# A change to a kernel

A Trainium2 kernel in raw Bass. Each change is traced through the code before it is run; then its result is given, and at the end why.

## The inputs

From the reference program:

~~~python
D_MODEL = 1024
BATCH = 1
SEQ = 2048
DEPTH = 1
DEC_BATCH = 8
DEC_SEQ = 16
PAST_LEN = 1024
CHUNK = 64
N_META = 16
Q_BLOCK = 128
H_A = 8
DH_A = 64
H_I = 4
D_IDX = 64
TOPK_MAX = 256
H_B = 4
DH_B = 64
DV_B = 2 * DH_B
D_MIX = H_A * DH_A + H_B * DV_B
D_FF = 4 * D_MODEL
SPLITS = (H_A * DH_A, DH_A, DH_A, H_I * D_IDX, D_IDX, H_I, H_B * 2 * DH_B, H_B * 2 * DH_B, H_B * DV_B)
D_IN = H_A * DH_A + 2 * DH_A + H_I * D_IDX + D_IDX + H_I + 2 * H_B * 2 * DH_B + H_B * DV_B
EPS = 1e-6
kernel_name = "hybrid_dsa_diffattn_streaming_step"
_drawn_inputs = setup_inputs
def setup_inputs(seed: int = 0) -> dict:
    key = jax.random.key(seed)
    ks = jax.random.split(key, 24)
    f32 = jnp.float32
    nrm = lambda k, s, sc: jax.random.normal(k, s, f32) * sc
    return {
        'x_prompt': nrm(ks[0], (BATCH, SEQ, D_MODEL), 1.0),
        'x_sample': nrm(ks[1], (DEC_BATCH, DEC_SEQ, D_MODEL), 1.0),
        'cache_a_k': nrm(ks[2], (DEPTH, DEC_BATCH, PAST_LEN, DH_A), 1.0),
        'cache_a_v': nrm(ks[3], (DEPTH, DEC_BATCH, PAST_LEN, DH_A), 1.0),
        'cache_a_idx_k': nrm(ks[4], (DEPTH, DEC_BATCH, PAST_LEN, D_IDX), 1.0),
        'cache_b_k': nrm(ks[5], (DEPTH, DEC_BATCH, PAST_LEN, H_B, 2, DH_B), 1.0),
        'cache_b_v': nrm(ks[6], (DEPTH, DEC_BATCH, PAST_LEN, H_B, DV_B), 1.0),
        'meta_tokens': nrm(ks[7], (N_META, D_MODEL), 1.0),
        'attn_norm_g': 1.0 + nrm(ks[8], (DEPTH, D_MODEL), 0.02),
        'w_in': nrm(ks[9], (DEPTH, D_MODEL, D_IN), D_MODEL ** -0.5),
        'idx_k_norm_g': 1.0 + nrm(ks[10], (DEPTH, D_IDX), 0.02),
        'idx_k_norm_b': nrm(ks[11], (DEPTH, D_IDX), 0.02),
        'lambda_q1': nrm(ks[12], (DEPTH, DH_B), 0.1),
        'lambda_k1': nrm(ks[13], (DEPTH, DH_B), 0.1),
        'lambda_q2': nrm(ks[14], (DEPTH, DH_B), 0.1),
        'lambda_k2': nrm(ks[15], (DEPTH, DH_B), 0.1),
        'subln_g': 1.0 + nrm(ks[16], (DEPTH, DV_B), 0.02),
        'w_o': nrm(ks[17], (DEPTH, D_MIX, D_MODEL), D_MIX ** -0.5),
        'mlp_norm_g': 1.0 + nrm(ks[18], (DEPTH, D_MODEL), 0.02),
        'w_up': nrm(ks[19], (DEPTH, D_MODEL, D_FF), D_MODEL ** -0.5),
        'w_down': nrm(ks[20], (DEPTH, D_FF, D_MODEL), D_FF ** -0.5),
        'final_norm_g': 1.0 + nrm(ks[21], (D_MODEL,), 0.02),
    }
def setup_inputs(seed=0):
    import zlib
    import numpy as np
    out = dict(_drawn_inputs(seed))
    spreads = {}
    factors = {'lambda_q2': 8.0,
     'subln_g': 5.308,
     'mlp_norm_g': 3.489,
     'final_norm_g': 7.623,
     'idx_k_norm_b': 2.766}
    for name, (base, spread) in spreads.items():
        noise = np.random.default_rng([zlib.crc32(name.encode()), seed]).standard_normal(out[name].shape)
        drawn = base * np.exp(spread * noise) if base else spread * noise
        out[name] = __import__('jax').numpy.asarray(drawn.astype(out[name].dtype))
    for name, factor in factors.items():
        out[name] = (out[name] * factor).astype(out[name].dtype)
    return out
~~~

## The kernel

This version passes the check below. Parts that the changes do not touch are left out, as marked.

~~~python
from contextlib import ExitStack
from dataclasses import dataclass
import numpy as np
import concourse.bass as bass
from concourse import mybir
F32 = mybir.dt.float32
F32R = mybir.dt.float32r
ALU = mybir.AluOpType
ACT = mybir.ActivationFunctionType
AX = mybir.AxisListType
ds = bass.ds
P = 128
D_MODEL, D_FF = 1024, 4096
N_META, SEQ, CHUNK = 16, 2048, 64
DEC_BATCH, DEC_SEQ, PAST = 8, 16, 1024
TOPK = 256
H_A, H_I, H_B, DH, DV_B = 8, 4, 4, 64, 128
EPS = 1e-6
LAM_INIT = 0.2
PT = SEQ // P
NT = PT + 1
ROWS = N_META + NT * P
PKEYS = N_META + SEQ
SKEYS = PAST + DEC_SEQ
DC = D_MODEL // P
KM = 2 + 2 * H_B
# ... lines 27 to 31 left out
QBLK = QM // 2
# ... lines 33 to 35 left out
HALF = PT // 2
# ... lines 37 to 43 left out
def project_keys(nc, xT, x, w, gain, ident, kn_gb, z_out, t_out, rinv):
# ... lines 45 to 49 left out
    NG = len(tgroups)
# ... lines 51 to 54 left out
    with ExitStack() as ctx:
        def sb(name, shape, dt=F32):
            return ctx.enter_context(nc.sbuf_tensor(tag + name, shape, dt))
        def sem(name):
            sems.append(nc.alloc_semaphore(tag + name))
            return sems[-1]
# ... lines 61 to 186 left out
        def _(pe):
            flat = stack[:, :, :, :].rearrange("p a b c -> p (a b c)")
            def products(n, par, b):
                a, size = banks[b]
                rows = rows_of(n)
                if after(n, 1):
                    pe.wait_ge(s_z, n * NB + (b + 1 - NB))
                for c in range(DC):
                    mm = chunk(n, par, b, c)
                mm.then_inc(s_acc, 1)
# ... lines 197 to 352 left out
def project_queries(nc, xT, w, gain, scale, rinv, kT, kv, qT, qS, scores, bounds, rows):
    TG = 512
    L = 1024
# ... lines 356 to 362 left out
    halves = [-(-n // L) for n in n_of]
    tiles = [t for a, size in GROUPS[:-1] for t in range(a // P, (a + size) // P) if t > 0]
# ... lines 365 to 374 left out
    with ExitStack() as ctx:
        def sb(name, shape, dt=F32):
            return ctx.enter_context(nc.sbuf_tensor("q" + name, shape, dt))
        def sem(name):
            sems.append(nc.alloc_semaphore("q" + name))
            return sems[-1]
# ... lines 381 to 426 left out
        TURNS = (1, 4, 7)
# ... lines 428 to 446 left out
        def _(sp):
# ... lines 448 to 478 left out
            def store(s):
# ... lines 480 to 631 left out
        def _(dve):
# ... lines 633 to 643 left out
            def add_scores(u):
# ... lines 645 to 656 left out
                else:
                    dve.wait_ge(s_ia, u + 1 - halves[t])
# ... lines 659 to 730 left out
def select_step(dve, s_sel, base, k, S, D, table, junk, v, powers, widths, n, given=None, by_sign=lambda h: False,
                at=None):
# ... lines 733 to 810 left out
def picking_plan(sections, act_tiles, act_rows, dve_tiles, dve_rows, lag, early=0):
    act_plan, dve_plan, order = [], [], []
    act_i = act_h = dve_i = dve_h = 0
    bisected, closed = {("early", i): -1 for i in range(early)}, {}
    closing, mask_free = None, 0
    for s, (turns, slots) in enumerate(sections):
# ... lines 817 to 826 left out
        for _ in range(slots):
            if closing is None and mask_free <= s:
                ready = [key for key in bisected if key not in closed and (key[0] == "dve" or bisected[key] < s)]
                if ready:
                    closing = (min(ready, key=lambda key: (bisected[key], key)), 0)
                    order.append(closing[0])
            if closing is not None:
                (kind, i), part = closing
                dve.append((kind, i, "close", part))
                closing = ((kind, i), part + 1)
                if part + 1 == len(CLOSE_PARTS):
                    closed[kind, i] = s
                    closing, mask_free = None, s + lag
# ... lines 840 to 893 left out
def closing_plan(sections, turns, early, lag):
    act_plan, dve_plan, order = [], [], []
    turns = list(turns)
    bisected, closed = {("early", i): -1 for i in range(early)}, {}
    closing, mask_free = None, 0
    for s, (count, slots) in enumerate(sections):
# ... lines 900 to 905 left out
        for _ in range(slots):
            if closing is None and mask_free <= s:
                ready = [key for key in bisected if key not in closed and bisected[key] < s]
                if ready:
                    closing = (min(ready, key=lambda key: (bisected[key], key)), 0)
                    order.append(closing[0])
            if closing is not None:
                (kind, i), part = closing
                dve.append((kind, i, part))
                closing = ((kind, i), part + 1)
                if part + 1 == len(CLOSE_PARTS):
                    closed[kind, i] = s
                    closing, mask_free = None, s + lag
# ... lines 919 to 921 left out
def act_bisect(act, chain, i, h, powers, bounds):
# ... lines 923 to 926 left out
    if h == 0:
        act.wait_ge(chain.s_load[r], 16 * (i // len(chain.S) + 1))
        act.activation(widths[:, :], powers[:, :], ACT.Copy, scale=bounds[:, t:t + 1]).then_inc(chain.s_pick, 1)
    act.wait_ge(chain.s_pick, base + count_step(h, 1))
    act.activation(chain.junk[:, 0:n], chain.row(i), ACT.Sign, bias=mid if h else 0.0, scale=-1.0,
                   accum_out=cnt).then_inc(chain.s_pick, 1)
    if h == HALVINGS - 1:
        return
    act.wait_ge(chain.s_pick, base + count_step(h, 1) + 1)
    act.activation(step, cnt, ACT.Sign, bias=chain.limits[:, t:t + 1], scale=-1.0).then_inc(chain.s_pick, 1)
    act.wait_ge(chain.s_pick, base + count_step(h, 1) + 2)
    if h == 0:
        act.activation(mid, step, ACT.Copy, scale=widths[:, 1:2]).then_inc(chain.s_pick, 1)
    else:
        act.activation(mid, step, ACT.Identity, bias=mid, scale=widths[:, h + 1:h + 2]).then_inc(chain.s_pick, 1)
def dve_bisect(dve, chain, i, h, powers, bounds):
    n, t, r = chain.keys(i), chain.tiles[i], i % len(chain.S)
    if h == 0:
        dve.wait_ge(chain.s_load[r], 16 * (i // len(chain.S) + 1))
        if i > 0:
            dve.wait_ge(chain.s_pick, i * BISECT)
    first = 0 if h == 0 else count_step(h, 1)
# ... lines 949 to 963 stand in the diff
        select_step(dve, s_close, 0, 0, chain.row(i), D[:, 0:n], None, None, chain.v[r], None, chain.widths[r][:, :],
                    n, None, lambda h: by_sign, count_step(HALVINGS - 1, SEL_FIRST) + 1 + k)
def load_row(engine, chain, i, scores):
    t, n = chain.tiles[i], chain.keys(i)
    engine.dma_start(chain.row(i), scores[t * P:(t + 1) * P, 0:n]).then_inc(chain.s_load[i % len(chain.S)], 16)
def hand_over(engine, chain, i, D, s_close, s_store, closed, scores, masks):
    t, n = chain.tiles[i], chain.keys(i)
    engine.wait_ge(s_close, (closed + 1) * CLOSE)
    engine.dma_start(masks[t * P:(t + 1) * P, 0:n], D[:, 0:n]).then_inc(s_store, 16)
    if i + len(chain.S) < len(chain.tiles):
        load_row(engine, chain, i + len(chain.S), scores)
# ... lines 975 to 1002 left out
class Floor:
    def __init__(self, nc, base):
        self.nc, self.base, self.next, self.top, self.at = nc, base, 0, 0, {}
    def place(self, name, shape, dt=F32):
# ... lines 1007 to 1009 left out
        self.next += size
        self.top = max(self.top, self.next)
# ... lines 1012 to 1021 stand in the diff
    blk = [t + 2 for t in tiles]
    nearest = [P * (PT - 1 - t) for t in tiles]
    masked = [t > 0 for t in tiles]
    first_masked = 0 if masked[0] else 1
    halves = [-(-n // L) for n in n_of]
    groups = [-(-b // 4) for b in blk]
    KEYS = n_of[-1]
    XW = blk[-1] * P
    VG = groups[-1]
    NG = TN * JOBS
    SLOPE = SLOPE_A + [s for s in SLOPE_B for _ in range(2)]
    def applied(g):
        return g % JOBS < H_A or g % 2 == 1
    if True:
        def sb(name, shape, dt=F32):
            return floor.place(tag + name, shape, dt)
        def sem(name):
            return new_sem(tag + name)
        FAR = nearest[-1]
        K = sb("K", [P, KM - 1, KEYS], F32R)
        QA = [sb(f"QA{i}", [P, H_A, 2, P], F32R) for i in range(QR)]
        DA = [sb(f"DA{i}", [P, KEYS]) for i in range(2)]
        V = sb("V", [P, blk[-1], VCOLS])
        X = [sb(f"X{i}", [P, XW]) for i in range(XB)]
        QB = [sb(f"QB{i}", [P, 2 * H_B, 2, P], F32R) for i in range(QR)]
        DT = sb("DT", [P, PKEYS - FAR])
# ... lines 1048 to 1055 stand in the diff
        mx = sb("mx", [P, 4, 4])
        sm = sb("sm", [P, 4])
        ri = sb("ri", [P, 4])
# ... lines 1059 to 1061 left out
        LG = psum("LG", [P, 2, L])
        TP = [psum(f"TP{i}", [P, 4, P]) for i in range(2)]
        PV = [psum(f"PV{i}", [P, 512]) for i in range(2)]
        s_c = sem("s_c")
        s_ka = [sem(f"s_ka{t}") for t in range(TN)]
# ... lines 1067 to 1095 left out
        s_ft = sem("s_ft")
        s_fc = sem("s_fc")
        s_fs = sem("s_fs")
# ... lines 1099 to 1114 left out
        def bank_users():
            banks, bank_use = [], {}
# ... lines 1117 to 1134 left out
        bank_of, bank_use = bank_users()
        def run_sync(sp):
            def keys(t):
                a = n_of[t] - P if t else 0
                sp.dma_start(K[:, 0:1, a:n_of[t]].bitcast(F32), kT[:, 0:1, a:n_of[t]]).then_inc(s_ka[t], 16)
            def map_keys(t):
                a = n_of[t] - P if t else 0
                sp.dma_start(K[:, 1:KM - 1, a:n_of[t]].bitcast(F32), kT[:, 2:KM, a:n_of[t]]).then_inc(s_kb[t], 16)
            def queries(dst, t, first, maps, done):
                load_queries(sp, dst[t % QR][:, :, :, :].bitcast(F32), qT, first, maps // 2, T0 + t, done[t % QR])
            def values(c):
                a, b = 4 * c, min(4 * c + 4, blk[-1])
                sp.dma_start(V[:, a:b, :], kv[a * P:b * P, KCOLS:KV].rearrange("(b p) v -> p b v", p=P))\
# ... lines 1148 to 1154 stand in the diff
                    sp.dma_start(QA[0][copy * DH:(copy + 1) * DH, :, :, :].bitcast(F32)
                                 .rearrange("d (h b) u q -> d h b (u q)", h=2)[:, :, part, :],
                                 qT[T0, :, part, :, :].rearrange("(h d) b u q -> d h b (u q)", h=2)).then_inc(done, 16)
                if part == first:
                    keys(0)
                    sp.dma_start(DT[:, nearest[0] - FAR:PKEYS - FAR], dist[:, nearest[0]:PKEYS]).then_inc(s_d0, 16)
            for dst, src in ((idn[:, :], ident), (DT[:, 0:nearest[0] - FAR], dist[:, FAR:nearest[0]]), (lam4, lambdas),
                             (gB[:, :], sub_g)):
                sp.dma_start(dst, src).then_inc(s_c, 16)
            for c in range(groups[0]):
# ... lines 1165 to 1185 left out
            sp.wait_ge(s_fs, 16 * TN)
# ... lines 1187 to 1222 left out
        def run_tensor(pe):
# ... lines 1224 to 1230 left out
            def logits_until(count):
                for g in range(used["logits"], min(count, NG)):
                    logits(g)
                used["logits"] = max(used["logits"], min(count, NG))
            def logits(g):
# ... lines 1236 to 1238 left out
                if m == 0:
                    pe.wait_ge(s_ka[t], 16)
# ... lines 1241 to 1260 left out
            def apply_pair(g):
# ... lines 1262 to 1270 left out
                def products(k):
                    if m == 0:
                        pe.wait_ge(s_v[k], 16)
                    if k == 0 and g >= 4:
                        pe.wait_ge(s_out, outputs_before(g - 2))
                    pe.wait_ge(s_pt, place(g + 1, k) + 1)
                    last = min(4 * k + 4, blk[t]) - 1
                    for j in range(4 * k, last + 1):
                        for r in range(2):
                            mm = pe.matmul(pv[r * DH:(r + 1) * DH, 0:P], V[:, j, 0:DH],
                                           PTr[place(g + r, k) % RING][:, j - 4 * k, :],
                                           start=(j == 0), stop=(j == blk[t] - 1), tile_position=(0, r * DH))
                            if j == last:
                                mm.then_inc(s_pvg, 1)
                for h in (g, g + 1):
                    transposes(h, 0)
                logits_until(g + 4)
                if groups[t] == 1 and m > 0:
                    fold(g - 2)
                for k in range(1, groups[t]):
                    for h in (g, g + 1):
# ... lines 1292 to 1300 stand in the diff
                a = DH + (m - H_A) // 2 * DV_B
                pv = PV[g // 2 % 2]
                def transposes(k):
                    bank = free_bank()
                    for j in range(4 * k, min(4 * k + 4, blk[t])):
                        tr = pe.transpose(bank[:, j - 4 * k, :], X[g % XB][:, j * P:(j + 1) * P], idn[:, :])
                    tr.then_inc(s_tr, 1)
                def products(k):
                    n = place(g, k)
                    if k == 0:
                        pe.wait_ge(s_out, outputs_before(g - 3))
                    pe.wait_ge(s_pt, n + 1)
                    for j in range(4 * k, min(4 * k + 4, blk[t])):
                        mm = pe.matmul(pv[:, 0:DV_B], PTr[n % RING][:, j - 4 * k, :], V[:, j, a:a + DV_B],
                                       start=(j == 0), stop=(j == blk[t] - 1))
                    mm.then_inc(s_pvg, 1)
                transposes(0)
                if m == H_A + 1:
                    fold(g - 3)
# ... lines 1320 to 1325 stand in the diff
                pe.wait_ge(s_fo, t + 1)
                for k in range(2):
                    bank = free_bank()
                    for j in range(4):
                        c = 4 * k + j
                        tr = pe.transpose(bank[:, j, :], O[t % 2][:, c * P:(c + 1) * P], idn[:, :])
                    tr.then_inc(s_ft, 1)
            pe.wait_ge(s_x0, 1)
            for i in range(WARM):
                pe.matmul(PV[0][:, :], X[0][:, 0:P], X[0][:, 0:512], start=True, stop=True)
            logits_until(FIRST - 1)
            pe.wait_ge(s_c, 64)
            for g in range(NG):
                t = g // JOBS
                if g % JOBS == 2 and t > 0:
                    finish(t - 1)
                if g % JOBS >= H_A:
# ... lines 1343 to 1349 stand in the diff
            finish(TN - 1)
        def run_scalar(act):
            def softmax(g):
                t = g // JOBS
                act.wait_ge(s_lx, halves_before(g + 1))
                if g >= 4:
                    act.wait_ge(s_ri, (g - 4) // 2 + 1)
                    if (g - 4) % JOBS >= H_A:
                        act.wait_ge(s_cf, combined_before(g - 3 + g % 2))
                k = halves[t] - 1
                act.activation(X[g % XB][:, 0:n_of[t]], X[g % XB][:, 0:n_of[t]], ACT.Exp,
                               bias=mx[:, g % 4, k:k + 1], scale=-1.0,
                               accum_out=sm[:, g % 4:g % 4 + 1]).then_inc(s_ex, 1)
            def copy(g, k):
# ... lines 1364 to 1367 left out
                if n >= RING:
                    act.wait_ge(s_pvg, n - RING + 1)
                act.activation(PTr[n % RING][:, 0:size, :], TP[bank_use[("p", n)] % 2][:, 0:size, :],
# ... lines 1371 to 1396 stand in the diff
            act.wait_ge(s_lam, 2)
            act.activation(lv[:, 2:4], lv[:, 0:2], ACT.Exp).then_inc(s_lam, 1)
            for g in range(NG):
# ... lines 1400 to 1409 left out
        def run_vector(dve):
            for i in range(XB):
                dve.memset(X[i][:, :], 0.0).then_inc(s_x0, 1)
            dve.wait_ge(s_x0, XB)
            def take(g):
# ... lines 1415 to 1417 left out
                if g >= XB:
                    if applied(g - XB):
                        dve.wait_ge(s_tr, turned(g - XB))
                    else:
                        dve.wait_ge(s_cb, combined_before(g - XB + 1))
# ... lines 1423 to 1425 left out
                for k in range(halves[t]):
                    h = halves_before(g) + k
                    a, b = k * L, min(n, k * L + L)
                    D = DA[t % 2][:, a:b] if picked else DT[:, nearest[t] - FAR + a:nearest[t] - FAR + b]
# ... lines 1430 to 1436 left out
            def invert_sums(g):
                i = g % 4
                dve.wait_ge(s_ex, g + 2)
                if g >= 4:
                    dve.wait_ge(s_out, outputs_before(g - 2))
                dve.reciprocal(ri[:, i:i + 2], sm[:, i:i + 2]).then_inc(s_ri, 1)
            def combine(g):
                n = n_of[g // JOBS]
                i, j = g % 4, combined_before(g)
                c = cf[:, j % 2:j % 2 + 1]
                dve.wait_ge(s_ri, g // 2 + 1)
                dve.tensor_scalar(c, sm[:, i:i + 1], lv[:, 5:6], ri[:, i + 1:i + 2], ALU.mult, ALU.mult)\
                    .then_inc(s_cf, 1)
                dve.wait_ge(s_cf, j + 1)
                x = X[(g + 1) % XB][:, 0:n]
                dve.scalar_tensor_tensor(x, x, c, X[g % XB][:, 0:n], ALU.mult, ALU.add).then_inc(s_cb, 1)
# ... lines 1453 to 1460 left out
            def output(g):
# ... lines 1462 to 1464 left out
                    i, a, size, b = g % 4, m * DH, DH, P + m % 2 * DH
                    dve.wait_ge(s_fold, folds_before(g - g % 2) + 1)
                else:
# ... lines 1468 to 1474 stand in the diff
                dve.wait_ge(s_out, outputs_before((t + 1) * JOBS))
                if t > 0:
# ... lines 1477 to 1479 left out
                for h in range(H_B):
                    o = O[t % 2][:, H_A * DH + h * DV_B:H_A * DH + (h + 1) * DV_B]
# ... lines 1482 to 1501 left out
            for i in range(2):
                dve.tensor_tensor_reduce(out=OM[:, i * DH:(i + 1) * DH], in0=lam4[:, 2 * i, :],
                                         in1=lam4[:, 2 * i + 1, :], scale=1.0, scalar=0.0,
# ... lines 1505 to 1511 left out
            for g in range(NG):
                t, m = divmod(g, JOBS)
# ... lines 1514 to 1525 stand in the diff
                    invert_sums(g)
                    if m >= H_A:
                        combine(g)
                if g > 0 and (m - 1) % JOBS > H_A and applied(g - 1):
# ... lines 1530 to 1534 left out
                if g - NG in (-6, -4, -2, -1):
# ... lines 1536 to 1548 left out
def attend_sample(nc, cache_ka, cache_kb, cache_va, cache_vb, kv, qS, dist, slopes, pick, spread, ident, lambdas,
                  sub_g, oA, oB, oT, hosted, scores, masks, bounds, rows):
    Q = DEC_SEQ
    B = DEC_BATCH
# ... lines 1553 to 1555 left out
    JOBS = 2 * B
# ... lines 1557 to 1559 left out
    PLAN = [(0, 10), (0, 5)] + [(2, 0)] * (B - 2) + [(5, 1)] * (2 * B) + [(4, 1)] * 2 + [(0, 2)] * (B - 2)
    TURNS = [(i, h) for a in range(0, len(hosted), 2) for h in range(HALVINGS) for i in (a, a + 1)]
    sems = []
    with ExitStack() as ctx:
        def sb(name, shape, dt=F32):
            return ctx.enter_context(nc.sbuf_tensor("s" + name, shape, dt))
        def sem(name):
            sems.append(nc.alloc_semaphore("s" + name))
            return sems[-1]
        KA = sb("KA", [P, B, SKEYS])
        KB = [sb(f"KB{i}", [P, H_B, SKEYS]) for i in range(2)]
# ... lines 1571 to 1580 left out
        DA = sb("DA", [P, SKEYS])
        DAr = sb("DAr", [P, SKEYS], F32R)
        DT = sb("DT", [P, SKEYS])
        X = [sb(f"X{i}", [P, XW]) for i in range(2)]
# ... lines 1585 to 1589 left out
        HD = [sb(f"HD{i}", [P, N_META + P * HALF]) for i in range(2)]
        O = KB[1][:, 0, 0:D_MODEL]
        SP = [PTr[i][:, :, :] for i in range(2)]
# ... lines 1593 to 1597 left out
        OT = X[1][:, 0:D_MODEL].rearrange("p (c q) -> p c q", c=DC)
        gB = sb("gB", [P, DV_B])
        lam4 = OAs[:, 0:4, :]
# ... lines 1601 to 1621 left out
        s_ka = [sem(f"s_ka{b}") for b in range(B)]
# ... lines 1623 to 1626 left out
        s_kn = sem("s_kn")
# ... lines 1628 to 1657 left out
        s_ft = sem("s_ft")
        s_fc = sem("s_fc")
        s_fs = sem("s_fs")
# ... lines 1661 to 1667 stand in the diff
                           *([sem(f"s_act{name}{t}") for t in hosted]
                             for name in ("load", "width", "count", "step", "mid"))),
              "early": rows}
        act_plan, dve_plan, closing, closed_in = closing_plan(PLAN, TURNS, len(rows.tiles), 0)
        def act_section(act, section):
            for i, h in act_plan[section]:
                k = TURNS.index((i, h))
                relay_count(act, on["act"], i, h, TURNS[k - 1] if k > 0 else None)
        def dve_section(dve, section):
            for kind, i, part in dve_plan[section]:
# ... lines 1678 to 1692 stand in the diff
            for dst, src in ((idn[:, :], ident), (ZK, kv[ROW:ROW + P, 0:KCOLS])):
                sp.dma_start(dst, src).then_inc(s_id, 16)
            for half in range(2):
# ... lines 1696 to 1705 stand in the diff
                             qS[0:ABLK, rows, :].rearrange("b d q -> d b q")).then_inc(s_qs, 16)
                for c in range(2):
                    sp.dma_start(QSB[c * DH:(c + 1) * DH, half * (H_B // 2):(half + 1) * (H_B // 2), :],
                                 qS[BBLK:QBLK, rows, :].rearrange("(j c) d q -> c d j q", c=2)[c]).then_inc(s_qs, 16)
            for b in range(2, B):
                sp.dma_start(KA[:, b, 0:PAST], cache_ka[b]).then_inc(s_ka[b], 16)
            for dst, src in ((SP[0], spread[:, 0:B // 2, :]), (SP[1], spread[:, B // 2:B, :]), (DT[:, :], dist), (sl[:, :], slopes), (gB[:, :], sub_g), (lam4, lambdas)):
                sp.dma_start(dst, src).then_inc(s_c, 16)
            def new_keys(b):
                sp.dma_start(KB[b % 2][:, :, PAST:SKEYS], KN[:, 1:5, b * Q:(b + 1) * Q]).then_inc(s_kb[b % 2], 16)
            def stream_keys(b):
                i = b % 2
                if b >= 2:
                    sp.wait_ge(s_qk, b - 1)
                sp.dma_start(KB[i][:, :, 0:PAST], cache_kb[b]).then_inc(s_kb[i], 16)
                if b >= 2:
                    new_keys(b)
            def stream_values(b):
                i = b % 2
                if b == 0:
                    sp.wait_ge(s_z, 5)
                if b >= 2:
                    sp.wait_ge(s_pvg, GROUPS * (b - 1))
                sp.dma_start(VB[i][:, 0:PAST // P, :],
                             cache_vb[b].rearrange("(j p) v -> p j v", p=P)).then_inc(s_vb[i], 16)
# ... lines 1731 to 1749 stand in the diff
                        sp.dma_start(VA[:, c, 0:PAST // P, :],
                                     cache_va[c].rearrange("(j p) v -> p j v", p=P)).then_inc(s_va, 16)
                        sp.dma_start(VA[0:Q, c, PAST // P, :],
                                     kv[ROW + c * Q:ROW + (c + 1) * Q, KCOLS:KCOLS + DH]).then_inc(s_va, 16)
# ... lines 1754 to 1764 left out
            sp.dma_start(O[:, 0:H_A * DH], oA).then_inc(s_ol, 16)
            sp.wait_ge(s_fc, 2)
            sp.dma_start(oT[:, :, PT * P:NT * P], OT).then_inc(s_fs, 16)
            sp.wait_ge(s_fs, 16)
        @block.gpsimd
        def _(pool):
# ... lines 1771 to 1778 left out
            for section in range(B):
                pool_section(pool, section)
            for g in range(JOBS):
                for section in range(B + 2 * g, B + 2 * g + 2) if g < B else (2 * B + g,):
                    pool_section(pool, section)
                if g == B + 3:
                    pool.wait_ge(s_half, 1)
                    pool.wait_ge(s_fq, H_B)
# ... lines 1787 to 1794 stand in the diff
            for j in range(5):
                tr = pe.transpose(PV[j // 4][:, (j % 4) * P:(j % 4 + 1) * P], ZK[:, j * P:(j + 1) * P], idn[:, :])
# ... lines 1797 to 1799 left out
            def scores(c):
                pe.wait_ge(s_kt2, 2 * c + 2)
                pe.wait_ge(s_ka[2 * c], 16)
                pe.wait_ge(s_ka[2 * c + 1], 16)
# ... lines 1804 to 1824 left out
            def logits(g):
                kind, b = divmod(g, B)
# ... lines 1827 to 1847 left out
            def apply(g):
                kind, b = divmod(g, B)
# ... lines 1850 to 1860 left out
                def products(k):
                    n = g * GROUPS + k
                    if k == 0 and g >= 2:
                        pe.wait_ge(s_out, g - 1)
                    pe.wait_ge(s_pt, n + 1)
                    for j in range(4 * k, min(4 * k + 4, NB)):
                        if kind == 0:
                            for h in range(H_B):
                                r = slice(h * 2 * Q, (h + 1) * 2 * Q)
                                mm = pe.matmul(PV[g % 2][r, 0:DV_B], PTr[n % 3][:, j % 4, r],
                                               VB[b % 2][:, j, h * DV_B:(h + 1) * DV_B],
                                               start=(j == 0), stop=(j == NB - 1), tile_position=(0, h * 2 * Q))
                        else:
                            mm = pe.matmul(PV[g % 2][:, 0:DH], PTr[n % 3][:, j % 4, :], VA[:, b, j, :],
                                           start=(j == 0), stop=(j == NB - 1))
                    mm.then_inc(s_pvg, 1)
                if g == 0:
                    pe.wait_ge(s_kn, 2)
# ... lines 1879 to 1892 left out
            for k, landed in ((1, s_fo), (0, s_ol)):
# ... lines 1894 to 1897 left out
                tr.then_inc(s_ft, 1)
        @block.scalar
        def _(act):
            def softmax(g):
                act.wait_ge(s_nm, g + 1)
                kind = g // B
                act.activation(X[g % 2][:, 0:SKEYS], X[g % 2][:, 0:SKEYS], ACT.Exp,
                               bias=nm[:, g % 2:g % 2 + 1], scale=sl[:, 1 - kind:2 - kind],
                               accum_out=sm[:, g % 2:g % 2 + 1]).then_inc(s_ex, 1)
# ... lines 1907 to 1926 left out
            act.activation(KN[:, 0:4, :].rearrange("p j q -> p (j q)"), PV[0][:, :], ACT.Copy).then_inc(s_kn, 1)
            act.activation(KN[:, 4, :], PV[1][:, 0:P], ACT.Copy).then_inc(s_kn, 1)
            act.wait_ge(s_kn, 2)
            for b in range(B):
                act.activation(KA[:, b, PAST:SKEYS], KN[:, 0, b * Q:(b + 1) * Q], ACT.Copy).then_inc(s_kt2, 1)
# ... lines 1932 to 1950 left out
            for i, k in enumerate((1, 0)):
                act.wait_ge(s_ft, i + 1)
# ... lines 1953 to 1955 left out
        def _(dve):
# ... lines 1957 to 1993 left out
            dve.wait_ge(s_kn, 2)
            def take(g):
                kind = g // B
# ... lines 1997 to 2010 left out
            def output(g):
                kind, b = divmod(g, B)
# ... lines 2013 to 2086 left out
def feed_forward(nc, floor, regions, att, new_sem, tag, first, sizes, x, oT, w_o, w_up, w_down, gain, final_g, y,
                 hosted=(), scores=None, masks=None, bounds=None):
# ... lines 2089 to 2098 left out
    if True:
        room = {name: [a, b] for name, a, b, names in regions}
        home = {tensor: name for name, a, b, names in regions for tensor in names}
        def sb(name, shape, dt=F32):
            region = room[home.get(name, "spare")]
            floor.next = region[0]
            tensor = floor.place(tag + name, shape, dt)
            region[0] = floor.next
            assert region[0] <= region[1], (name, home.get(name), region)
            return tensor
        def sem(name):
            return new_sem(tag + name)
# ... lines 2111 to 2165 left out
        def chain(name, tiles, rows):
# ... lines 2167 to 2172 left out
        if hosted:
# ... lines 2174 to 2176 left out
            D = sb("D", [P, PKEYS])
            s_pow = sem("s_pow")
            s_bd = sem("s_bd")
            s_close = sem("s_close")
            s_store = sem("s_store")
            on = {"act": chain("a", hosted[0], 2), "dve": chain("d", hosted[1], 1)}
            act_plan, dve_plan, closing, closed_in = picking_plan(
                ([(1, 1)] * OW + ([(0, 0), (0, 1), (1, 1), (1, 1)] + [(1, 1), (2, 1)] * 2) * UPS) * len(sizes),
                len(hosted[0]), 2, len(hosted[1]), 1, 3)
        def act_section(act, section):
            for i, h in act_plan[section] if hosted else ():
                if i == 0 and h == 0:
                    act.wait_ge(att.stored, 16 * HALF)
# ... lines 2190 to 2200 left out
        def groups(engine, group):
# ... lines 2202 to 2258 left out
        def load_o(pool, g, t):
# ... lines 2260 to 2263 left out
            pool.dma_start(TR[t % 2][:, :, :], oT[:, :, token(g, t):token(g, t) + P]).then_inc(s_o[t % 2], 16)
        def prepare(pool):
# ... lines 2266 to 2273 left out
            pool.wait_ge(*att.heads_queried)
            load_o(pool, 0, 0)
            load_o(pool, 0, 1)
        def run_gpsimd(pool):
# ... lines 2278 to 2287 left out
            pool.wait_ge(att.stored, 16 * HALF)
# ... lines 2289 to 2318 left out
            if hosted:
                pool.wait_ge(s_store, 16 * len(closing))
# ... lines 2321 to 2325 left out
        def out_product(pe, g, nt, t, h):
# ... lines 2327 to 2332 left out
            if g == 0 and u == 4:
                pe.wait_ge(*att.outputs)
                pe.wait_ge(*att.transposed)
# ... lines 2336 to 2347 left out
        def first_product(pe):
            pe.wait_ge(*att.taken)
# ... lines 2350 to 2425 left out
        def high_part(act, i):
            if i < 2:
                act.wait_ge(*att.first_maps_read)
                w_high(act, 0, 0, i)
            else:
                act.wait_ge(*att.keys_read)
                o_high(act, 0, i - 2)
        def run_scalar(act):
# ... lines 2434 to 2442 left out
            def group(g, nt, final):
# ... lines 2444 to 2449 left out
                def h_square(t):
                    act.wait_ge(att.stored, 16 * HALF)
# ... lines 2452 to 2454 left out
                if hosted and g == 0:
                    act.wait_ge(s_bd, 16)
                    act.wait_ge(s_pow, HALVINGS + len(hosted[0]))
# ... lines 2458 to 2533 left out
        def run_vector(dve):
# ... lines 2535 to 2544 left out
            if hosted:
                dve.wait_ge(s_bd, 16)
                dve.wait_ge(s_pow, HALVINGS + len(hosted[0]))
# ... lines 2548 to 2648 left out
def prompt_part(nc, tags, tiles, sizes, kT, kv, qT, masks, dist, ident, lambdas, sub_g, oT, x, w_o, w_up, w_down,
                gain, final_g, y, hosted=(), scores=None, bounds=None):
    sems = []
    with ExitStack() as ctx:
        def new_sem(name):
            sems.append(nc.alloc_semaphore(name))
            return sems[-1]
        def psum(name, shape):
            return ctx.enter_context(nc.psum_tensor(tags[0] + name, shape, F32))
# ... lines 2658 to 2665 stand in the diff
        values = floor.start_of(a + "V")
        early = ["W_raw0", "W_raw1"], ["W_hi0", "W_lo0"], ["A_hi", "A_lo"]
        if hosted:
# ... lines 2669 to 2680 left out
        mlp, made = feed_forward(nc, floor, regions, att, new_sem, tags[1], tiles[0], sizes, x, oT, w_o, w_up, w_down,
# ... lines 2682 to 2705 left out
FIRST = [4, 5, 6]
EARLY = [1, 7, 2, 3]
LATE = [15, 9, 14, 10, 13], [12, 11, 8]
def streaming_step(nc, xT, x, w_keys, w_queries, attn_gain, q_scale, idx_norm, ident, p_dist, s_dist, slopes, pick,
# ... lines 2710 to 2712 left out
    kT = nc.dram_tensor("kT", (P, KM, ROWS), F32).ap()
    qT = nc.dram_tensor("qT", (PT, P, QBLK, 2, P), F32).ap()
    qS = nc.dram_tensor("qS", (QBLK, P, P), F32).ap()
    rinv = nc.dram_tensor("rinv", (ROWS, 1), F32).ap()
    scores = nc.dram_tensor("scores", (SEQ, PKEYS), F32).ap()
    masks = nc.dram_tensor("masks", (SEQ, PKEYS), F32).ap()
    bounds = nc.dram_tensor("bounds", (P, PT), F32).ap()
    oA = nc.dram_tensor("oA", (P, H_A * DH), F32).ap()
    oB = nc.dram_tensor("oB", (P, 2 * H_B * DV_B), F32).ap()
    oT = nc.dram_tensor("oT", (P, DC, tokens), F32).ap()
    project_keys(nc, xT, x, w_keys, attn_gain, ident, idx_norm, kv, kT, rinv)
    with ExitStack() as ctx:
        def sb(name, shape):
            return ctx.enter_context(nc.sbuf_tensor("e" + name, shape, F32))
        rows = Relay(FIRST, [sb(f"S{t}", [P, N_META + P * (t + 1)]) for t in FIRST], [sb(f"v{t}", [P, 8]) for t in FIRST],
                     [sb(f"w{t}", [P, HALVINGS]) for t in FIRST], None, [], [], [], [], [])
# ... lines 2729 to 2735 left out
def kernel(**inputs):
# ... lines 2737 to 2790 left out
    kv_out = nc.dram_tensor("kv", (ROWS, KVW), F32, kind="ExternalOutput").ap()
# ... lines 2792 to 2794 left out
    y, kv = result["y"], result["kv"]
# ... lines 2796 to 2804 left out
~~~

## The check

Each version is built for the chip and then run in the instruction-level simulator with its race detector on. The run must end, and the outputs must be finite and agree with the reference within bounds. A version can fail by a data race, a semaphore race, a deadlock, NaN or inf, wrong values, a read of memory that it has not written, or a refusal by the build. The simulator fills memory that was never written with NaN and refuses most reads of bytes that still belong to an earlier tile. The race detector takes semaphore waits and drains, with what follows from them, as order. Queue order serves between TensorE's matmuls and transposes, except in the row-tile case below; on another engine it does not order a compute instruction's write after an earlier compute instruction's read, whatever the distance. It also counts as data races, when nothing orders them, two engines on one PSUM bank and 32-partition quadrant, reads included; two matmuls from different row tiles of one tiling mode into one bank and quadrant; and two Pool instructions in which different Q7 cores both read or both write the same 16 partitions, the cores being counted from each operand's start partition. A wait on an engine's compute instruction covers its earlier compute instructions. Most reads of SBUF or PSUM bytes last written under another tensor's name are refused, padding included.

## Change 1, to the kernel above

~~~diff
--- before.py
+++ after.py
@@ -949,15 +949,15 @@
     for k in range(first, min(count_step(h, 1) + SEL_EACH, BISECT)):
         select_step(dve, chain.s_pick, i * BISECT, k, chain.row(i), None, None, chain.junk[:, 0:n], chain.v[r],
                     powers[:, :], chain.widths[r][:, :], n, bounds[:, t:t + 1])
-def dve_close(dve, chain, i, part, D, s_close, s_store, closed, by_sign):
+def dve_close(dve, chain, i, part, D, s_close, s_store, closed, by_sign, ring=1):
     n, r = chain.keys(i), i % len(chain.S)
     if part == 0:
         if chain.s_pick is not None:
             dve.wait_ge(chain.s_pick, (i + 1) * BISECT)
         if closed > 0:
             dve.wait_ge(s_close, closed * CLOSE)
-        if closed > 0 and s_store is not None:
-            dve.wait_ge(s_store, 16 * closed)
+        if closed >= ring:
+            dve.wait_ge(s_store, 16 * (closed // ring))
     for k in CLOSE_PARTS[part]:
         if k > 0:
             dve.wait_ge(s_close, closed * CLOSE + k)
@@ -1012,10 +1012,11 @@
         return tensor
     def start_of(self, name):
         return self.at[name][0]
-def attend_prompt(nc, floor, psum, new_sem, tag, tiles, kT, kv, qT, masks, dist, ident, lambdas, sub_g, oT, then):
+def attend_prompt_pairs(nc, floor, psum, new_sem, tag, tiles, kT, kv, qT, masks, dist, ident, lambdas, sub_g, oT,
+                        then):
     JOBS = QM - H_I
     L = 1024
-    XB, FIRST, WARM, RING = 4, 4, 4, 4
+    XB, FIRST, WARM, RING = 4, 4, 4, 6
     T0, TN = tiles[0], len(tiles)
     QR = 2 if T0 == 0 else 1
     n_of = [N_META + P * (t + 1) for t in tiles]
@@ -1048,8 +1049,8 @@
         PTr = [sb(f"PTr{i}", [P, 4, P]) for i in range(RING)]
         OM = ES = sb("ES", [P, P])
         O = [sb(f"O{i}", [P, D_MODEL]) for i in range(2)]
-        OT = sb("OT", [P, DC, P])
-        lam4 = OT[:, 0:2, :].rearrange("p c (a d) -> p (c a) d", d=DH)
+        OT = [o[:, :].rearrange("p (c q) -> p c q", q=P) for o in O]
+        lam4 = O[1][:, 0:4 * DH].rearrange("p (a d) -> p a d", d=DH)
         gB = sb("gB", [P, DV_B])
         lv = sb("lv", [P, 8])
         half = sb("half", [P, 4])
@@ -1148,7 +1149,7 @@
                     .then_inc(s_v[c], 16)
             def store(t):
                 sp.wait_ge(s_fc, 2 * t + 2)
-                sp.dma_start(oT[:, :, (T0 + t) * P:(T0 + t + 1) * P], OT[:, :, :]).then_inc(s_fs, 16)
+                sp.dma_start(oT[:, :, (T0 + t) * P:(T0 + t + 1) * P], OT[t % 2]).then_inc(s_fs, 16)
             first, rest = (slice(0, 1), slice(1, ABLK))
             for part, done in ((first, s_q0), (rest, s_qa[0])):
                 for copy in range(2):
@@ -1292,9 +1293,12 @@
                         transposes(h, k)
                     if k == 1 and m > 0:
                         fold(g - 2)
-                    products(k - 1)
+                    if k % 2 == 0:
+                        products(k - 2)
+                        products(k - 1)
                 logits_until(g + 5)
-                products(groups[t] - 1)
+                for k in range((groups[t] - 1) // 2 * 2, groups[t]):
+                    products(k)
             def apply(g):
                 t, m = divmod(g, JOBS)
                 pe.wait_ge(s_cb, combined_before(g))
@@ -1320,6 +1324,8 @@
                 for k in range(1, groups[t]):
                     transposes(k)
                     products(k - 1)
+                    if k == 1 and m == H_A + 1:
+                        logits_until(g + 4)
                 logits_until(g + 5)
                 products(groups[t] - 1)
             def finish(t):
@@ -1343,7 +1349,7 @@
                     if applied(g):
                         apply(g)
                     else:
-                        logits_until(g + (4 if g % JOBS == H_A and halves[t] > 2 else 5))
+                        logits_until(g + (4 if g % JOBS == H_A else 5))
                 elif g % 2 == 0:
                     apply_pair(g)
             then().first_product(pe)
@@ -1371,26 +1377,22 @@
                                ACT.Copy).then_inc(s_pt, 1)
             def take_pair(g):
                 t = g // JOBS
-                for k in range(max(groups[t], 3)):
-                    if k in (1, 2) and g + 1 + k < NG:
-                        softmax(g + 1 + k)
+                for k in range(max(groups[t], 4)):
+                    if k in (1, 3) and g + 2 + k // 2 < NG:
+                        softmax(g + 2 + k // 2)
                     if k < groups[t]:
                         copy(g, k)
                         copy(g + 1, k)
             def take(g):
                 t = g // JOBS
+                if g + 2 < NG:
+                    softmax(g + 2)
                 for k in range(groups[t] if applied(g) else 0):
-                    if k == 2 and g + 2 < NG:
-                        softmax(g + 2)
                     copy(g, k)
-                if (groups[t] <= 2 or not applied(g)) and g + 2 < NG:
-                    softmax(g + 2)
             def finish(t):
-                if t > 0:
-                    act.wait_ge(s_fs, 16 * t)
                 for k in range(2):
                     act.wait_ge(s_ft, 2 * t + k + 1)
-                    act.activation(OT[:, 4 * k:4 * k + 4, :], TP[bank_use[("f", 2 * t + k)] % 2][:, :, :],
+                    act.activation(OT[t % 2][:, 4 * k:4 * k + 4, :], TP[bank_use[("f", 2 * t + k)] % 2][:, :, :],
                                    ACT.Copy).then_inc(s_fc, 1)
             softmax(0)
             softmax(1)
@@ -1468,7 +1470,7 @@
                     i, a, size, b = g % 4 - 1, H_A * DH + (m - H_A) // 2 * DV_B, DV_B, 0
                     dve.wait_ge(s_pvg, turned(g))
                 if m == 0 and t > 1:
-                    dve.wait_ge(s_ft, 2 * (t - 1))
+                    dve.wait_ge(s_fs, 16 * (t - 1))
                 dve.tensor_scalar(O[t % 2][:, a:a + size], PV[g // 2 % 2][:, b:b + size], ri[:, i:i + 1], None,
                                   ALU.mult).then_inc(s_out, 1)
             def finish(t):
@@ -1514,12 +1516,15 @@
                 first = m >= H_A and halves[t] > 1
                 if m % 2 == 0 and 0 < m <= H_A:
                     sum_up(g - 2)
-                if m % 2 == 0 and first:
+                if m % 2 == 0 and m > H_A and first:
                     invert_sums(g)
                     combine(g)
                 if m % 2 == 1 and 0 < m - 1 <= H_A:
                     output(g - 3)
                     output(g - 2)
+                if m == H_A - 1 and halves[t] > 1:
+                    invert_sums(g + 1)
+                    combine(g + 1)
                 if g + 3 < NG:
                     take(g + 3)
                 if m % 2 == 0 and not first:
@@ -1661,7 +1666,7 @@
         bd = sb("bd", [P, PT])
         s_bd = sem("s_bd")
         s_close = sem("s_close")
-        s_store = [sem(f"s_store{j}") for j in range(len(hosted) + len(rows.tiles))]
+        s_store = [sem(f"s_store{i}") for i in range(2)]
         on = {"act": Relay(hosted, [sb(f"actS{t}", [P, N_META + P * (t + 1)]) for t in hosted],
                            [sb(f"actv{t}", [P, 8]) for t in hosted], [sb(f"actw{t}", [P, HALVINGS]) for t in hosted],
                            sb("actjunk", [P, N_META + P * (max(hosted) + 1)], mybir.dt.int8),
@@ -1678,15 +1683,13 @@
                 if part == 0 and kind == "act":
                     dve.wait_ge(on["act"].s_count[i], HALVINGS)
                 j = closing.index((kind, i))
-                if part == 0 and j >= 2:
-                    dve.wait_ge(s_store[j - 2], 16)
-                dve_close(dve, on[kind], i, part, HD[j % 2], s_close, None, j, True)
+                dve_close(dve, on[kind], i, part, HD[j % 2], s_close, s_store[j % 2], j, True, 2)
         def pool_section(pool, section):
             for i, h in act_plan[section]:
                 relay_move(pool, on["act"], i, h, powers, bd)
             for j, (kind, i) in enumerate(closing):
-                if closed_in[j] == section and section >= 2:
-                    hand_over(pool, on[kind], i, HD[j % 2], s_close, s_store[j], j, scores, masks)
+                if closed_in[j] == section:
+                    hand_over(pool, on[kind], i, HD[j % 2], s_close, s_store[j % 2], j, scores, masks)
         block = ctx.enter_context(nc.Block())
         @block.sync
         def _(sp):
@@ -1696,10 +1699,10 @@
                 rows = slice(half * DH, half * DH + DH)
                 sp.dma_start(QS[DH:P, half * (H_I // 2):(half + 1) * (H_I // 2), :],
                              qS[ABLK:BBLK, rows, :].rearrange("b d q -> d b q")).then_inc(s_qi, 16)
+            sp.dma_start(KA[:, 0, 0:PAST], cache_ka[0]).then_inc(s_ka[0], 16)
+            sp.dma_start(KA[:, 1, 0:PAST], cache_ka[1]).then_inc(s_ka[1], 16)
             for r in range(2):
                 sp.dma_start(PK[r * DH:(r + 1) * DH, :], pick).then_inc(s_ws0, 16)
-            for b in range(2):
-                sp.dma_start(KA[:, b, 0:PAST], cache_ka[b]).then_inc(s_ka[b], 16)
             for half in range(2):
                 rows = slice(half * DH, half * DH + DH)
                 sp.dma_start(QS[0:DH, half * (H_A // 2):(half + 1) * (H_A // 2), :],
@@ -1731,19 +1734,13 @@
                 sp.dma_start(VB[i][0:Q, PAST // P, :],
                              kv[ROW + b * Q:ROW + (b + 1) * Q, KCOLS + DH:KV]).then_inc(s_vb[i], 16)
             stream_keys(0)
-            stream_keys(1)
-            sp.wait_ge(s_kn, 2)
-            new_keys(0)
-            new_keys(1)
-            stream_values(0)
-            stream_values(1)
-            for j, (kind, i) in enumerate(closing):
-                if closed_in[j] < 2:
-                    hand_over(sp, on[kind], i, HD[j % 2], s_close, s_store[j], j, scores, masks)
-            stream_keys(2)
-            for b in range(2, B):
+            for b in range(B):
                 if b + 1 < B:
                     stream_keys(b + 1)
+                if b == 0:
+                    sp.wait_ge(s_kn, 2)
+                    new_keys(0)
+                    new_keys(1)
                 stream_values(b)
                 if b >= B // 2:
                     for c in range(2 * b - B, 2 * b - B + 2):
@@ -1787,8 +1784,8 @@
                     pool.tensor_scalar(fs[:, 4:8], fs[:, 0:4], 1.0 / DV_B, EPS, ALU.mult, ALU.add).then_inc(s_fe, 1)
                     pool.wait_ge(s_fe, 1)
                     pool.tensor_tensor(fs[:, 4:8], fs[:, 4:8], half[:, :], ALU.pow).then_inc(s_fr, 1)
-            for store in s_store:
-                pool.wait_ge(store, 16)
+            for i in range(2):
+                pool.wait_ge(s_store[i], 16 * ((len(closing) + 1 - i) // 2))
         @block.tensor
         def _(pe):
             pe.wait_ge(s_id, 32)
@@ -2658,8 +2655,9 @@
         floor = Floor(nc, -(-nc.sbuf_base // 32) * 32)
         limit = nc.sbuf_usable_end - floor.base
         entry = []
-        att = attend_prompt(nc, floor, psum, new_sem, tags[0], tiles, kT, kv, qT, masks, dist, ident, lambdas, sub_g,
-                            oT, lambda: entry[0])
+        attend = attend_prompt_pairs
+        att = attend(nc, floor, psum, new_sem, tags[0], tiles, kT, kv, qT, masks, dist, ident, lambdas, sub_g, oT,
+                     lambda: entry[0])
         a = tags[0]
         keys, spare = floor.start_of(a + "K"), floor.top
         first_queries, distances = floor.start_of(a + "QA0"), floor.start_of(a + "DA0")
~~~

### Trace

1. Hunks in order.
 - `dve_close`: gains `ring=1`; the wait becomes `16 * (closed // ring)`.
 - Prompt attention: renamed; `RING` 4 to 6 (`PTr`).
 - `OT` becomes two views of `O[0]`, `O[1]`; `lam4` moves into `O[1]`.
 - `store(t)` reads `OT[t % 2]`.
 - `apply_pair`: products issued two groups at a time.
 - `apply` and the main loop: `logits_until` points move.
 - ACT: `softmax` moves in `take_pair` and `take`; `finish` loses its wait on `s_fs`.
 - DVE `output`: `s_ft` wait becomes `s_fs >= 16 * (t - 1)`.
 - DVE loop: the `m == 8` invert/combine moves to `m == 7`.
 - Sample part: `s_store` becomes two semaphores, the early hand-overs move from SP to Pool, and the SP load order changes.
 - `prompt_part`: calls the new name.

2. Does `dve_close` still protect HD? With ring 2, j=2 waits `s_store[0] >= 16`, j=3 waits `s_store[1] >= 16`, j=4 waits `s_store[0] >= 32`. The DMA of j is issued after `s_close` reaches `(j+1)*CLOSE`, and close j has already waited for store j-2. One store at a time is therefore in flight on each parity. The final waits `(len + 1 - i)//2` count the even and the odd j correctly. With ring 1, `closed >= 1` gives the old count.

3. Can Pool block in sections 0 and 1? PLAN gives those sections zero turns, so only hand-overs stand there. They need the DVE closes. Close j=2 needs store 0, issued by Pool after close 0. The three early rows have three slots, so `load_row` is not reached. Pool lines 1771 to 1778 are left out. No cycle is visible.

4. SP order: keys 0, keys 1, `s_kn`, new keys 0 and 1, values 0, then keys 2 (`s_qk >= 1`), values 1. `s_qk` 1 comes from the first logits and needs no `VB[1]`. The totals on `s_kb` are unchanged. `KA[:, 0]` and `KA[:, 1]` have their own semaphores. This closes.

5. Space: two more `PTr` tiles are 2 x 2048 = 4096 bytes; the removed `OT` was 8 x 128 x 4 = 4096 bytes. The sum is level. The views `"p (c q) -> p c q"` give [P, 8, 128]; `lam4` is [P, 4, 64], as before.

6. Ring against deferred products, five groups: transposes k=0,1,2 make places 0 to 5 of the pair. Copy n waits `s_pvg >= n - 5`, so copy 5 needs nothing of this pair. At k=2 products 0 and 1 go out (s_pvg +4). Copies 6 and 7 need 1 and 2, copies 8 and 9 need 3 and 4. At k=4 products 2 and 3 are issued, and the tail issues 4. Tails: groups 4 gives 2,3; groups 3 gives 2; groups 2 gives 0,1; groups 1 gives 0. Each product runs once and no copy waits for a later one.

7. ACT order: `take_pair` issues softmax g+2 at k=1 and g+3 at k=3, and `max(groups, 4)` ensures k=3. Softmax(g+3) needs DVE take(g+3) of iteration g and logits(g+3) from `logits_until(g + 4)`, both before any product it could block. `take(11)` needs softmax(13), hence take(13) at iteration 10, whose combine needs softmax(11) from `take(9)`, which is earlier.

8. DVE at m=7: `invert_sums(8)` waits `s_ex >= 10`, softmax(9), done in `take_pair(6)` at k=3. It waits `outputs_before(6)`, and outputs 4 and 5 precede it in this iteration. `combine(8)` reads X[0], X[1], both covered by `s_ex`. The m=8 branch is excluded by `m > H_A`, so no double increment. PE's `logits_until(g + 4)` at m=8 reaches job 11, and job 12 follows inside apply(9), after fold(6), which frees outputs 6 and 7. No deadlock appears for two or three halves.

9. `OT` over `O`: transposes k=0 read columns 0:512 of `O[t%2]`; ACT writes those columns after `s_ft >= 2t+1`, while k=1 reads 512:1024. Disjoint and ordered. `lam4` in `O[1]` is read at the start, and the lambda chain goes through `s_lam` before tile 1 writes `O[1]`.

10. Who now orders the stores? Before, ACT `finish(t)` waited `s_fs >= 16*t` before writing OT; `s_fc` followed, and only then could SP issue `store(t)`. So store(t) was issued after store(t-1) had completed, and `s_fs` never had two DMAs in flight. That wait is removed. Now `store(t)` waits only `s_fc >= 2t+2`.

11. Tile t=2: DVE's output of job 32 waits `s_fs >= 16`, meaning store(0) has finished reading `O[0]`. Can store(1) be incrementing `s_fs` by then? Store(1) needs `s_fc >= 4`, from ACT `finish(1)`, from PE `finish(1)` at job 34. Output(32) is issued at DVE iteration 35 after `dve.wait_ge(s_fold, ...)`, and fold(32) is issued in `apply_pair(34)`, after PE `finish(1)`. Thus the finish transposes come before the DVE wait, and nothing printed makes ACT's copies or SP's issue of store(1) wait for it.

12. Does anything else put store(0) before store(1)? Tile 1's outputs skip the wait (`t > 1` false). At t=3 the wait is `s_fs >= 32`, while store(2) depends on tile 2's outputs, which waited only for 16, so stores 1 and 2 may likewise overlap. SP lines 1165 to 1185 are left out; the printed SP wait on `s_fs` is the final `16 * TN`.

13. Is one queue enough? The Trainium skill's DMA page says a DMA's +16 comes as separate increments of its engines, completion is not FIFO per issuing engine, and two DMAs in flight on one semaphore can let a later one's increments fill an earlier one's count. So `s_fs >= 16` can be met by part of store(0) plus part of store(1), and the DVE write to `O[0]` may meet store(0)'s read. The intermediate threshold is satisfiable by different increments. The end wait on the full total is immune.

14. Weighing: ring, product, softmax and hand-over changes close by count. The intermediate wait on `s_fs`, with stores t-2 and t-1 no longer serialized, does not close. The same fault also leaves O unprotected, but the ambiguous semaphore wait is its direct form. The forecast is a semaphore race, reserving a pass if a left-out SP line orders the stores.

Verdict before the run: it fails with a semaphore race (chance of passing: 23 in 100).

### Result

The version failed with a semaphore race.

~~~text
SemaphoreRace: DVE (I-17202) waits for semaphore $152 ps_fs >= 16, which can be met by SP (I-7812) (incremented it to 16) and also by SP (I-7820) (incremented it to 32): on hardware the wait may pass after either.
~~~

## Trying a fix

Steps 10 to 13 found it: ps_fs >= 16 is the DVE wait of tile 2, and I-7812 and I-7820 are likely store(0) and store(1). The repair is to complete store(t-1) before store(t) is issued; SP's store does so and keeps the one counter and its total.

~~~diff
--- before.py
+++ after.py
@@ -1150,4 +1150,6 @@
             def store(t):
                 sp.wait_ge(s_fc, 2 * t + 2)
+                if t > 0:
+                    sp.wait_ge(s_fs, 16 * t)
                 sp.dma_start(oT[:, :, (T0 + t) * P:(T0 + t + 1) * P], OT[t % 2]).then_inc(s_fs, 16)
             first, rest = (slice(0, 1), slice(1, ABLK))
~~~

Each store's increments now follow the full count of the store before, so `s_fs >= 16 * (t - 1)` can only mean stores 0 to t-2. SP waits only on a DMA that it issued earlier, so no cycle arises if the left-out calls run in tile order. No count or space changes. The remaining risk is a second fault in the aliased `O`, the moved products or the left-out SP lines, which the race hid. Chance of passing: 82 in 100.

The patched version passed the check.

The run confirms that ordering each store after the one before removes the race, and that the deferred products, the ring and the hand-overs pass together; none was tested alone, and the patched version was not run on a chip. The patch cures the fault. It gives up the overlap of two stores and holds SP's later work behind that wait. Tile order of the stores rested on left-out lines. A semaphore per parity would be another mend.

## Why change 1 failed

A threshold below the total has one meaning only if the next DMA on that semaphore is issued after the counted increments have all arrived, or after the wait has passed. The Trainium skill's DMA page gives the reason: each DMA's 16 arrives in parts, and completion is not FIFO per issuing engine. Before the change, ACT's wait on `s_fs` in `finish(t)` supplied that order. A chip could be harmed: DVE could overwrite `O[0]` while the first store still reads it (not run).

The trace in hindsight. Steps 10 to 13 decided it: the removed ACT wait, the new DVE threshold, and the second store free to increment before that wait passes. Recounting jobs 32 and 34 and `s_fc >= 4` agrees with the code. Steps 3, 4 and 12 leaned on left-out Pool, `s_qk` and SP lines. The result settles step 12's doubt for the first two stores, since nothing unseen on SP orders them. The patched version supports the closings on ring, products, softmax and hand-over, which it keeps unchanged. The danger to `O[0]` named in steps 13 and 14 is the same fault, and the patched version does not have it.

To carry over. When a staging buffer is doubled and a wait on its store semaphore is dropped or moved, check for every intermediate threshold that the next DMA on that semaphore cannot be issued before the counted ones have completed or the wait has passed. Use of one queue does not supply that order.
